# A change to a kernel

A Trainium2 kernel in raw Bass. Each change is traced through the code before it is run; then its result is given, and at the end why.

## The inputs

From the reference program:

~~~python
D_MODEL = 1024
BATCH = 1
SEQ = 256
DEPTH = 1
CHUNK = 64
Q_BLOCK = 128
MIX_WIDTH = D_MODEL
POOL_WIDTH = MIX_WIDTH // 2
POOL_WINDOWS = (2, 4, 8, 16)
POOL_GROUPS = len(POOL_WINDOWS)
POOL_GROUP_DIM = POOL_WIDTH // POOL_GROUPS
ATTN_WIDTH = MIX_WIDTH - POOL_WIDTH
DIFF_HEAD_DIM = 64
V_HEAD_DIM = 2 * DIFF_HEAD_DIM
N_DIFF_HEADS = ATTN_WIDTH // V_HEAD_DIM
IN_WIDTH = POOL_WIDTH + 3 * ATTN_WIDTH
D_FF = 2816
CONV_WIDTH = 3
ROPE_THETA = 10000.0
EPS = 1e-6
D_MIX = 2 * D_MODEL
SSD_WIDTH = D_MIX // 2
SSD_HEAD_DIM = 64
SSD_HEADS = SSD_WIDTH // SSD_HEAD_DIM
SSD_GROUPS = 2
SSD_STATE = 128
SSD_CONV = 4
SSD_XBC = SSD_WIDTH + 2 * SSD_GROUPS * SSD_STATE
ML_WIDTH = D_MIX - SSD_WIDTH
ML_HEADS = 8
ML_HEAD_DIM = ML_WIDTH // ML_HEADS
ML_CONV = 4
IN_COLS = (SSD_WIDTH + SSD_XBC + SSD_HEADS) + (4 * ML_WIDTH + 2 * ML_HEADS)
MOE_GROUPS = 4
EXPERTS_PER_GROUP = 8
N_EXPERTS = MOE_GROUPS * EXPERTS_PER_GROUP
TOP_K = 2
D_EXPERT = D_MODEL // 2
STAB_INIT = -1e30
def setup_inputs(seed=0):
    out = dict(first_inputs(seed))
    for name, value in second_inputs(seed + 1).items():
        if name != "x":
            out[name + "_2"] = value
    return out
def setup_inputs(seed=0):
    import zlib
    import numpy as np
    out = dict(_drawn_inputs(seed))
    spreads = {}
    factors = {'lambda_k2': 4.926,
     'conv_b': 2.695,
     'ml_conv_b_2': 3.43,
     'ml_i_bias_2': 64.0,
     'ml_norm_w_2': 12.517,
     'router_e_b_2': 24.151,
     'norm_f_w_2': 8.023,
     'lambda_q1': 3.803,
     'ssd_conv_b_2': 4.544,
     'ssd_norm_w_2': 4.34,
     'norm2_w_2': 3.085,
     'router_g_b_2': 5.183}
    for name, (base, spread) in spreads.items():
        noise = np.random.default_rng([zlib.crc32(name.encode()), seed]).standard_normal(out[name].shape)
        drawn = base * np.exp(spread * noise) if base else spread * noise
        out[name] = __import__('jax').numpy.asarray(drawn.astype(out[name].dtype))
    for name, factor in factors.items():
        out[name] = (out[name] * factor).astype(out[name].dtype)
    return out
~~~

## The kernel

This version passes the check below. Parts that the changes do not touch are left out, as marked.

~~~python
from contextlib import ExitStack
import numpy as np
import concourse.bass as bass
from concourse import mybir
P = 128
T = 2
S = 256
D = 1024
ALU = mybir.AluOpType
ACT = mybir.ActivationFunctionType
F32 = mybir.dt.float32
F32R = mybir.dt.float32r
I32 = mybir.dt.int32
AX = mybir.AxisListType.X
# ... lines 15 to 21 left out
NT = 5
# ... lines 23 to 37 left out
_at = 0
for _n, _k in BR_ROWS:
# ... lines 40 to 46 stand in the diff
for _n, _k in CN_COLS:
    CN[_n] = _at
    _at += _k
NCN = _at
# ... lines 51 to 53 left out
def constants():
    c = np.zeros((P, NCN), np.float32)
    i = np.arange(P)
# ... lines 57 to 63 stand in the diff
    c[:, CN["chm"]:CN["chm"] + 384] = np.concatenate([chm, 0 * chm, chm], 1)
    c[:, CN["invf"]:CN["invf"] + 32] = inv_freq()[None]
# ... lines 66 to 87 left out
HALF_C = ((0, 128), (128, 384))
def numbered(names):
# ... lines 90 to 95 stand in the diff
V_ROUTE = numbered(["h2l", "ge2", "mm", "units", "dm", "gates"])
A_ROUTE = numbered(["h2h", "ge2", "dm"])
P_ROUTE = numbered(["counts", "gates"])
HROW = numbered(["mix", "ffn", "n1", "n2"])
TOK0 = numbered(["q", "k", "v", "p", "z0", "z1", "v0", "v1", "o0", "o1", "wm0", "wm1", "we0", "we1"])
# ... lines 101 to 106 stand in the diff
CVT = numbered([("xbc", c, f) for c in range(6) for f in range(2)]
               + [(n, c, f) for c in range(4) for n in ("mq", "mk") for f in range(2)])
# ... lines 109 to 127 left out
PI = {n: i for i, n in enumerate(PIECES)}
# ... lines 129 to 137 left out
def piece_src(a, name):
# ... lines 139 to 149 left out
    if kind in ("z0", "z1", "v0", "v1", "o0", "o1"):
        c0 = {"z0": 0, "z1": 512, "v0": 4624, "v1": 5136, "o0": 5648, "o1": 6160}[kind]
# ... lines 152 to 155 left out
class Count:
    def __init__(self, sem):
        self.sem, self.n = sem, 0
    def up(self):
        self.n += 1
        return self.sem
def bc(ap, *shape):
    return ap.broadcast_to(list(shape))
def build(nc, a, out):
    ctx = ExitStack()
    with ctx:
        def sb(name, *shape, dt=F32):
            return ctx.enter_context(nc.sbuf_tensor(name, [P, *shape], dt))
        def sem(name):
            return ctx.enter_context(nc.semaphore("s_" + name))
# ... lines 171 to 173 left out
        HTH, HTL = sb("HTH", 8, S, dt=F32R), sb("HTL", 8, S, dt=F32R)
        MXH, MXL = sb("MXH", 8, S, dt=F32R), sb("MXL", 8, S, dt=F32R)
        wsh, wsl = sb("wsh", 288, dt=F32R), sb("wsl", 288, dt=F32R)
        cn = sb("cn", NCN)
        pt = sb("pt", NPT)
        br = sb("br", NBR)
        X = sb("X", T, D)
        H = sb("H", T, D)
# ... lines 182 to 187 stand in the diff
            n = int(np.prod(shape))
            v = BIG[:, at:at + n]
            if len(shape) == 2:
                v = v.rearrange("p (a b) -> p a b", a=shape[0])
            return v
# ... lines 193 to 199 stand in the diff
            return br[:, BR[name]:BR[name] + n]
        smat = [2]
        def small(n):
            v = sm[:, smat[0]:smat[0] + n]
            smat[0] += n
            assert smat[0] <= 400
            return v
        ss, rs = small(2), small(2)
        posf = small(2)
        lm = small(6)
        mx, nm, sums, rc, cc, esq = small(4), small(8), small(16), small(2), small(2), small(8)
# ... lines 211 to 220 stand in the diff
        IG = G[:, :, 16:24]
        ZZ, XBCT, XS, VV = big(0, T, D), big(2048, 12, S), big(5120, T, D), big(7168, T, D)
# ... lines 223 to 232 left out
        gb = big(9216, D)
        UB = [CV[:, 0:2, :], CV[:, 2:4, :]]
# ... lines 235 to 248 stand in the diff
        wr_raw = cvf[:, 0:288]
        RB = H[:, 1, :]
# ... lines 251 to 283 left out
        tri, ones = ux[:, 0:128], ux[:, 128:256]
# ... lines 285 to 292 left out
        d_x = [sem(f"d_x{t}") for t in range(T)]
        d_cn, d_cn2, d_pt, d_pos, d_br, d_pa, d_pw, d_gb, d_wsm, d_iota, d_wrt, d_gbf, d_out = (
# ... lines 295 to 324 stand in the diff
                if i >= RAW:
                    if is_whole(i - RAW):
                        e.wait_ge(p_used, i - RAW + 1)
# ... lines 328 to 388 left out
        def scalar(e):
            own = Count(own_a)
            def split(i):
                if i >= HL:
                    e.wait_ge(p_used, i - HL + 1 if not is_whole(i - HL) else i - 2 * HL + 1)
                e.wait_ge(d_raw[i % RAW], 16 * (i // RAW + 1))
                e.activation(WH[i % HL][:, :], raw[i % RAW][:, :], ACT.Copy).then_inc(a_wh, 1)
# ... lines 396 to 404 left out
            def columns(name, gname, k0, banks, dh):
                for j, w in enumerate(banks):
                    e.wait_ge(p_cols, COL[name, j])
                    for i in range(2):
                        k = k0 + 2 * j + i
                        e.activation(dh[:, 2 * j + i, :], bank[w][:, i * 256:(i + 1) * 256], ACT.Copy,
                                     scale=ptcol(gname, k)).then_inc(a_colh, 1)
# ... lines 412 to 503 left out
            for g in range(NG + 1):
                if g < NG:
                    split(PI["gate", g] + 2)
                    split(PI["val", g] + 2)
                    for f in range(2):
# ... lines 509 to 515 left out
                        for half in range(2):
                            c = 22 * half + j
                            e.activation(ub[:, half, :], bank[w][:, half * 256:half * 256 + 256], ACT.Identity,
                                         bias=ptcol("conv_b", c), scale=ptcol("conv_w", 88 + c)).then_inc(a_upi, 1)
# ... lines 520 to 532 left out
            def conv(kind, c, banks):
                cw, cb, n = (("ssd_conv_w_2", "ssd_conv_b_2", 12) if kind == "xbc"
                             else ("ml_conv_w_2", "ml_conv_b_2", 16))
                for f in range(2):
# ... lines 537 to 553 left out
                    e.wait_ge(v_cvt, k)
# ... lines 555 to 558 left out
            for c in range(6):
# ... lines 560 to 568 stand in the diff
            e.activation(LE, LE, ACT.Ln, bias=1.0).then_inc(a_ln, 1)
            e.activation(AV, brow("ssd_a_log_2", 16), ACT.Exp).then_inc(a_aexp, 1)
            def z_job(c):
                for kh in range(2):
                    split(PI[f"z{c}", kh] + 2)
                for t in range(T):
                    evac(f"z{c}", t, PI[f"z{c}", 1])
                    e.activation(ZZ[:, t, c * 512:(c + 1) * 512], bank[6 + t][:, :], ACT.Silu).then_inc(a_zs, 1)
            z_job(0)
            for t in range(T):
# ... lines 579 to 584 stand in the diff
                    k = 2 * g + t
                    e.wait_ge(v_gz, k + 1)
                    if k > 1:
                        e.wait_ge(a_gsq, k - 1)
                    e.activation(cvf[:, t * 512:(t + 1) * 512], XS[:, t, g * 512:(g + 1) * 512], ACT.Square,
                                 accum_out=gss[:, k:k + 1]).then_inc(a_gsq, 1)
            fill = [(n, kh) for n in ("v0", "v1", "o0", "o1") for kh in range(2)]
            for h in range(17):
                if h < 16:
# ... lines 594 to 600 stand in the diff
                    if kh:
                        c = int(n[1])
                        for t in range(T):
# ... lines 604 to 607 left out
                            else:
                                e.activation(OG[:, t, c * 512:(c + 1) * 512], bank[6 + t][:, :],
                                             ACT.Copy).then_inc(a_og, 1)
                if h == 9:
                    gated_squares(0)
                elif h == 13:
# ... lines 614 to 622 stand in the diff
                if h > 1:
                    e.wait_ge(p_mlv, h - 1)
                e.activation(ST[h % 2], bank[MLY[h]][:, 0:384], ACT.Copy).then_inc(a_stc, 1)
            def centre_squares(g):
                for t in range(T):
                    e.wait_ge(v_cen, 2 * g + t + 1)
# ... lines 629 to 634 left out
            for h in range(8):
# ... lines 636 to 646 left out
                    split(PI["wm1", 1] + 2)
# ... lines 648 to 660 stand in the diff
                    columns("ml0", "ml_norm_w_2", 0, (0, 2), HTH[:, 0:4, :])
# ... lines 662 to 758 left out
        def vector(e):
            own = Count(own_v)
            def split(i):
                e.wait_ge(a_wh, splits_before(i) + 1)
                r, h, l = raw[i % RAW][:, :], WH[i % HL], WL[i % HL]
                e.tensor_tensor(l[:, :], r, h[:, :].bitcast(F32), ALU.subtract).then_inc(v_wl, 1)
# ... lines 765 to 772 left out
            def columns(name, gname, k0, banks, dh, dl):
                for j, w in enumerate(banks):
                    e.wait_ge(a_colh, 2 * COL[name, j])
                    for i in range(2):
                        m = e.scalar_tensor_tensor(out=dl[:, 2 * j + i, :], in0=bank[w][:, i * 256:(i + 1) * 256],
                                                   scalar=ptcol(gname, k0 + 2 * j + i),
                                                   in1=dh[:, 2 * j + i, :].bitcast(F32), op0=ALU.mult,
                                                   op1=ALU.subtract)
                    m.then_inc(v_coll, 1)
# ... lines 782 to 799 left out
                e.tensor_scalar(ang[:, t, :], const("invf", 32), posf[:, t:t + 1], None,
                                ALU.mult).then_inc(own.up(), 1)
# ... lines 802 to 902 left out
            sv = sums.rearrange("p (h c) -> p c h", c=4)[:, 0:2, :]
# ... lines 904 to 969 left out
            def conv(kind, c, banks):
                cw, n = ("ssd_conv_w_2", 12) if kind == "xbc" else ("ml_conv_w_2", 16)
                for f in range(2):
# ... lines 973 to 988 left out
                    if kind != "xbc":
# ... lines 990 to 992 left out
                        e.scalar_tensor_tensor(out=dst, in0=u2, scalar=1.0, in1=u, op0=ALU.add,
                                               op1=ALU.mult).then_inc(v_qk, 1)
            for c in range(6):
                if c == 3:
                    e.wait_ge(a_whs, 1)
                    e.tensor_tensor(wsl[:, 0:256], ws_raw, wsh[:, 0:256].bitcast(F32),
                                    ALU.subtract).then_inc(v_wsl, 1)
# ... lines 1000 to 1006 stand in the diff
            e.wait_ge(a_ln, 1)
            e.scalar_tensor_tensor(out=DTv, in0=G[:, :, 0:16], scalar=0.0, in1=LE[:, :, 0:16], op0=ALU.max,
                                   op1=ALU.add).then_inc(own.up(), 1)
            e.scalar_tensor_tensor(out=LF, in0=G[:, :, 24:32], scalar=0.0, in1=LE[:, :, 24:32], op0=ALU.min,
                                   op1=ALU.subtract).then_inc(v_lf, 1)
            e.wait_ge(a_aexp, 1)
            e.tensor_scalar(AV, AV, -1.0, None, ALU.mult).then_inc(own.up(), 1)
            e.wait_ge(own.sem, own.n)
            e.tensor_tensor(ADT, DTv, bc(AV.unsqueeze(1), P, T, 16), ALU.mult).then_inc(v_adt, 1)
            for kh in range(2):
                split(PI["z0", kh] + 2)
# ... lines 1018 to 1030 stand in the diff
                    e.wait_ge(g_xsd, 2)
                    e.wait_ge(a_zs, 4)
                for t in range(T):
                    yv, zv = XS[:, t, g * 512:(g + 1) * 512], ZZ[:, t, g * 512:(g + 1) * 512]
                    e.tensor_tensor(yv, bank[2 * t + g][:, :], yv, ALU.add).then_inc(own.up(), 1)
                    e.wait_ge(own.sem, own.n)
                    e.tensor_tensor(yv, yv, zv, ALU.mult).then_inc(v_gz, 1)
            def group_norm(g):
                e.wait_ge(a_gsq, 2 * g + 2)
                mean_eps(grs[:, 2 * g:2 * g + 2], gss[:, 2 * g:2 * g + 2], 512).then_inc(v_ms, 1)
                e.wait_ge(g_rstd, RSTD[f"ssd{g}"])
                for t in range(T):
                    yv = XS[:, t, g * 512:(g + 1) * 512]
                    e.tensor_scalar(yv, yv, grs[:, 2 * g + t:2 * g + t + 1], None, ALU.mult).then_inc(v_gn, 1)
            fill = [(n, kh) for n in ("v0", "v1", "o0", "o1") for kh in range(2)]
            e.wait_ge(v_cbv, 2)
# ... lines 1047 to 1055 stand in the diff
                    group_norm(0)
                elif h == 13:
# ... lines 1058 to 1074 stand in the diff
                e.wait_ge(a_emx, 2 * h + 2)
                for t, (c0, c1) in enumerate(HALF_C):
                    m = e.tensor_tensor_reduce(DDi[:, c0:c1], bank[MLS[h]][:, c0:c1], DDi[:, c0:c1], KS, 0.0, ALU.mult,
                                               ALU.add, den[:, t, h:h + 1])
                    if t:
                        m.then_inc(v_sv, 1)
            def x_add(name, t, w, c, piece):
                xv = X[:, t, c * 512:(c + 1) * 512]
# ... lines 1083 to 1089 stand in the diff
                e.wait_ge(own.sem, own.n)
                e.wait_ge(a_nexp, g + 1)
                e.tensor_tensor(d4, d4, n4, ALU.max).then_inc(own.up(), 1)
                e.wait_ge(own.sem, own.n)
                e.reciprocal(d4, d4).then_inc(own.up(), 1)
# ... lines 1095 to 1120 left out
            def gate_heads(g):
# ... lines 1122 to 1125 left out
                for t in range(T):
                    yv = heads4(YM, t, g)
                    e.wait_ge(own.sem, own.n - 1 + t)
                    e.scalar_tensor_tensor(out=yv, in0=yv, scalar=0.5,
                                           in1=bc(va[:, 2 * t + g, :].unsqueeze(2), P, 4, 128), op0=ALU.mult,
# ... lines 1131 to 1141 stand in the diff
                if h == 4:
                    split(PI["wm0", 0] + 2)
# ... lines 1144 to 1249 left out
            lo, hi = (bc(const(n, NT).unsqueeze(1), P, 32, NT) for n in ("lo", "hi"))
# ... lines 1251 to 1324 left out
            og, ig = (bc(v.unsqueeze(1), P, NT, 32) for v in (off, inc))
# ... lines 1326 to 1422 left out
            for t in range(T):
                e.wait_ge(g_rstd, RSTD["out", t])
# ... lines 1425 to 1431 stand in the diff
            def row_powers(name):
# ... lines 1433 to 1436 left out
            for t in range(T):
                power(orr[:, 4 * t:4 * t + 4], RSTD["attn", t])
# ... lines 1439 to 1476 stand in the diff
                power(va[:, 2 * t + 1, :], RSTD["ml1", t])
            row_powers("n2")
            e.wait_ge(p_cols, COL["ml1", 1])
            for v in YACC:
                e.memset(v, 0.0).then_inc(g_yz, 1)
            row_powers("out")
        def tensor(e):
            def three(out_, ah, al, bh, bl, start, stop):
                e.matmul(out_, ah, bh, start=start, stop=False)
                e.matmul(out_, ah, bl, start=False, stop=False)
                return e.matmul(out_, al, bh, start=False, stop=stop)
# ... lines 1488 to 1497 left out
            def columns(src, banks, ready, free=()):
                for t in range(T):
                    e.wait_ge(ready[t][0], ready[t][1])
                    for j, w in enumerate(banks):
                        if t == 0 and free:
                            e.wait_ge(free[j][0], free[j][1])
                        for i in range(2):
                            m = e.transpose(bank[w][:, i * 256 + t * 128:i * 256 + (t + 1) * 128],
                                            src[:, t, (2 * j + i) * 128:(2 * j + i + 1) * 128], ident)
                        if t:
                            m.then_inc(p_cols, 1)
# ... lines 1509 to 1513 left out
            def tok_half(lh, ll, i, kh, banks, free=(), tok0=False, cols=None, ready=None, between=None):
                wh, wl = piece(i, 4)
                for t in range(T):
                    if free:
                        e.wait_ge(free[t][0], free[t][1])
                    for k in range(4):
                        if t == 0:
                            col_ready(cols, 4 * kh + k)
                        if ready and t == 0:
                            e.wait_ge(*ready[k])
                        ts = slice(t * 128, (t + 1) * 128)
                        p = three(bank[banks[t]][:, :], lh[:, 4 * kh + k, ts], ll[:, 4 * kh + k, ts], wh[:, k, :],
                                  wl[:, k, :], kh == 0 and k == 0, kh == 1 and k == 3)
                    if t:
                        p.then_inc(p_used, 1)
                    elif tok0:
                        p.then_inc(p_tok0, 1)
                    if t == 0 and between:
                        between()
            def feature_tiles(i, banks, c, free, half, between=None, cols=None):
                wh, wl = piece(i, 8)
                for f in range(2):
                    if free:
                        e.wait_ge(free[f][0], free[f][1])
                    for k in range(8):
                        if f == 0:
                            col_ready(cols, k)
                        fs = slice(f * 128, (f + 1) * 128)
                        p = three(bank[banks[f]][:, c:c + 256], wh[:, k, fs], wl[:, k, fs], HTH[:, k, :],
                                  HTL[:, k, :], k == 0, k == 7)
                    if f:
                        p.then_inc(p_used, 1)
                    elif half:
                        p.then_inc(p_ft0, 1)
                    if f == 0 and between:
                        between()
# ... lines 1550 to 1578 left out
            def av(h):
                at, vh, oc = AT[:, (h % 2) * 384:(h % 2) * 384 + 384], VV[:, :, h * 128:(h + 1) * 128], slice(
# ... lines 1581 to 1641 left out
            for g in range(NG + 1):
                if g < NG:
                    ws = (4, 5) if g % 2 else (6, 7)
                    feature_tiles(PI["gate", g], ws, 0,
                                  ((v_upt, 2 * g - 3), (v_upt, 2 * g - 2)) if g > 1 else (), False,
                                  cols=None if g else "ffn")
                    feature_tiles(PI["val", g], ws, 256, (), True)
                if g:
                    wh, wl = piece(PI["down", g - 1], 2)
                    for f in range(2):
                        j, s = 2 * (g - 1) + f, 2 * ((g - 1) % 2) + f
                        e.wait_ge(v_mxl, j + 1)
                        for t in range(T):
                            for hf in range(2):
                                ts, hs = slice(t * 128, (t + 1) * 128), slice(hf * 512, (hf + 1) * 512)
                                p = three(bank[2 * t + hf][:, :], MXH[:, s, ts], MXL[:, s, ts], wh[:, f, hs],
                                          wl[:, f, hs], j == 0, j == FF - 1)
                    p.then_inc(p_used, 1)
# ... lines 1660 to 1696 stand in the diff
                        e.wait_ge(a_xsc, b + 1)
                    else:
                        e.wait_ge(v_cbv, b + 1)
                    for k in range(4):
# ... lines 1701 to 1720 stand in the diff
                e.wait_ge(v_ww, h + 1)
                e.matmul(bank[hb][:, hc:hc + 64], ee[:, 0:128], xd0, start=True, stop=True)
                e.matmul(bank[2 + hb][:, hc:hc + 64], ee[:, 128:256], xd0, start=True, stop=False)
                e.matmul(bank[2 + hb][:, hc:hc + 64], ee[:, 256:384], xd1, start=False, stop=True).then_inc(p_y, 1)
# ... lines 1725 to 1727 left out
            for h in range(17):
                if h < 16:
                    ssd_seg(h)
                if h % 2 == 0 and h < 16:
                    n, kh = fill[h // 2]
                    tok_half(HTH, HTL, PI[n, kh], kh, (6, 7), () if kh else fill_free[n], tok0=kh)
                if h:
                    ssd_y(h - 1)
# ... lines 1736 to 1753 stand in the diff
                if h == 0:
                    e.wait_ge(v_coll, COL["ssd1", 1])
                elif h == 7:
                    e.wait_ge(v_sv, 7)
                else:
                    e.wait_ge(a_stc, h)
                e.wait_ge(v_qk, 4 * (h // 2) + 4)
                e.matmul(b[:, 0:128], q[:, 0:128], k[:, 0:128], start=True, stop=True)
# ... lines 1762 to 1768 stand in the diff
                for j in range(3):
                    m = e.transpose(bank[MLY[h]][:, j * 128:(j + 1) * 128], DD[h % 2][:, j * 128:(j + 1) * 128],
                                    ident)
                m.then_inc(p_mlT, 1)
# ... lines 1773 to 1781 left out
            def cvt_free(kind, c):
                k = CVT[kind, c, 0]
                return (v_cvt, k - 2), (v_cvt, k - 1)
# ... lines 1785 to 1791 stand in the diff
                ml_s(h)
# ... lines 1793 to 1947 left out
    cn, pool_a = constants()
# ... lines 1949 to 1972 left out
~~~

## The check

Each version is built for the chip and then run in the instruction-level simulator with its race detector on. The run must end, and the outputs must be finite and agree with the reference within bounds. A version can fail by a data race, a semaphore race, a deadlock, NaN or inf, wrong values, a read of memory that it has not written, or a refusal by the build. The simulator fills memory that was never written with NaN and refuses most reads of bytes that still belong to an earlier tile. The race detector takes semaphore waits and drains, with what follows from them, as order. Queue order serves between TensorE's matmuls and transposes, except in the row-tile case below; on another engine it does not order a compute instruction's write after an earlier compute instruction's read, whatever the distance. It also counts as data races, when nothing orders them, two engines on one PSUM bank and 32-partition quadrant, reads included; two matmuls from different row tiles of one tiling mode into one bank and quadrant; and two Pool instructions in which different Q7 cores both read or both write the same 16 partitions, the cores being counted from each operand's start partition. A wait on an engine's compute instruction covers its earlier compute instructions. Most reads of SBUF or PSUM bytes last written under another tensor's name are refused, padding included.

## Change 1, to the kernel above

~~~diff
--- before.py
+++ after.py
@@ -40,7 +40,7 @@
     BR[_n] = _at
     _at += _k
 NBR = _at
-CN_COLS = [("ident", 128), ("mh", 8), ("invf", 32), ("iota", 36), ("chm", 384), ("ux", 384), ("slt", 128), ("neg", 384), ("lo", NT), ("hi", NT),
+CN_COLS = [("ident", 128), ("mh", 8), ("invf", 32), ("iota", 36), ("chm", 384), ("ux", 384), ("esel", 24), ("neg", 384), ("lo", NT), ("hi", NT),
            ("up1", 1), ("slot", NT), ("ecode", 32 * NT), ("tcode", 32 * NT)]
 CN = {}
 _at = 0
@@ -57,7 +57,9 @@
     tri = (i[:, None] <= i[None, :]).astype(np.float32)
     c[:, CN["ident"]:CN["ident"] + 128] = np.eye(P)
     c[:, CN["ux"]:CN["ux"] + 384] = np.concatenate([tri, np.ones((P, P)), tri], 1)
-    c[:, CN["slt"]:CN["slt"] + 128] = i[:, None] > i[None, :]
+    for h in range(24):
+        for part in range(2):
+            c[(16 * part + h if h < 16 else 16 + 8 * part + h), CN["esel"] + h] = 1.0
     neg = np.where(i[None, :] > i[:, None], NEG, 0.0)
     c[:, CN["neg"]:CN["neg"] + 384] = np.concatenate([neg, 0 * neg, neg], 1)
     chm = np.where(i[None, :] // 64 > i[:, None] // 64, NEG, 0.0)
@@ -90,6 +92,9 @@
     return {n: i + 1 for i, n in enumerate(names)}
 COL = numbered([(s, j) for s in ("mix", "attn", "ffn", "n1", "ssd0", "ssd1", "ml0", "ml1", "n2")
                 for j in range(4 if s in ("mix", "ffn", "n1", "n2") else 2)])
+P_CUM = numbered(["sums", "turned", "max"])
+V_CUM = numbered(["bias", "rows", "max", "nmx"])
+A_CUM = numbered(["sel", "ident", "neg", "rows"])
 RSTD = numbered([(s, t) for s in ("mix", "attn", "ffn", "fin", "n1") for t in range(T)] + ["ssd0", "ssd1"]
                 + [(s, t) for s in ("ml0", "ml1", "n2", "out") for t in range(T)])
 SQ = numbered([(s, t) for s in ("mix", "ffn", "fin", "n1", "n2", "out") for t in range(T)])
@@ -101,6 +106,7 @@
 MLS = [4, 5, 4, 5, 4, 5, 4, 4]
 MLY = [5, 4, 5, 4, 5, 4, 5, 5]
 MIXB = [2, 3, 5, 7]
+SPB = {1: 0, 2: 4}
 GATB = [7, 0, 1, 2, 3, 4, 5, 6] * 2
 FT0 = numbered([("up", g) for g in range(NG)] + [("xbc", c) for c in range(6)]
                + [(n, c) for c in range(4) for n in ("mq", "mk")])
@@ -182,6 +188,7 @@
         TMP = sb("TMP", 2, 512)
         CV = sb("CV", 4, S)
         sm = sb("sm", 400)
+        RND = sb("RND", 792, dt=F32R)
         BIG = sb("BIG", 11264)
         bank = [ctx.enter_context(nc.psum_tensor(f"bank{i}", [P, 512], F32)) for i in range(8)]
         def big(at, *shape):
@@ -193,7 +200,7 @@
         cvf = CV[:, :, :].rearrange("p a b -> p (a b)")
         def const(name, n, at=0):
             return cn[:, CN[name] + at:CN[name] + at + n]
-        ident, slt, ux = const("ident", 128), const("slt", 128), const("ux", 384)
+        ident, ux = const("ident", 128), const("ux", 384)
         def ptcol(name, i=0, n=1):
             return pt[:, PT[name] + i:PT[name] + i + n]
         def brow(name, n):
@@ -211,10 +218,10 @@
         os_, orr = small(8), small(8)
         G = small(64).rearrange("p (t c) -> p t c", t=T)
         LE = small(64).rearrange("p (t c) -> p t c", t=T)
-        DTv, LF = (small(n).rearrange("p (t c) -> p t c", t=T) for n in (32, 16))
-        AV, ADT = small(16), small(32).rearrange("p (t c) -> p t c", t=T)
+        DTv, AL = (small(n).rearrange("p (t c) -> p t c", t=T) for n in (32, 48))
+        AV, ADT, LF = small(16), AL[:, :, 0:16], AL[:, :, 16:24]
         gss, grs = small(4), small(4)
-        mmx, nmx, den = (small(16).rearrange("p (t h) -> p t h", t=T) for _ in range(3))
+        nmt, nmx, den = (small(16).rearrange("p (t h) -> p t h", t=T) for _ in range(3))
         mu, va = (small(16).rearrange("p (b h) -> p b h", b=4) for _ in range(2))
         TBI = small(4).bitcast(I32)
         gs = [small(1) for _ in range(2)]
@@ -235,14 +242,15 @@
         ws_raw = big(10240, 256)
         CB = TMP[:, :, 0:384]
         XDT = H
-        LA = [big(9216 + 384 * i, 384) for i in range(2)]
+        CS, csn, RW, rv = (big(9216 + at, 2, n) for at, n in ((0, 24), (48, 16), (80, 48), (176, 8)))
+        RWr = RW.bitcast(F32R)
+        cmax = BIG[0:8, 9408:9664]
+        rowsT, esel, ident_r, neg_r = RND[0:48, 0:256], RND[0:48, 256:280], RND[:, 280:408], RND[:, 408:792]
         EE = [big(9216 + 768 + 384 * i, 384) for i in range(3)]
         OG = XBCT[:, 0:8, :].rearrange("p (t a) b -> p t (a b)", t=T)
         QKT = big(9216, 8, S)
-        RR = [big(2048 + 2048 + 384 * i, 384) for i in range(2)]
         DD = [big(384 * i, 384) for i in range(2)]
         ST = [big(768 + 384 * i, 384) for i in range(2)]
-        DG = big(4864, 256)
         YM = XS
         gbf = H[:, 0, :]
         iota = big(10240, NS)
@@ -295,30 +303,30 @@
             sem("d_" + n) for n in ("cn", "cn2", "pt", "pos", "br", "pa", "pw", "gb", "wsm", "iota", "wrt", "gbf",
                                     "out"))
         d_raw = [sem(f"d_raw{i}") for i in range(RAW)]
-        p_used, p_cols, p_tok0, p_rt, p_score, p_pmean, p_pmix, p_prob, p_av, p_ft0, p_sp, p_spT, p_cb, p_xsT = (
+        p_used, p_cols, p_tok0, p_rt, p_score, p_pmean, p_pmix, p_prob, p_av, p_ft0, p_sp, p_spT, p_cb, p_xsT, p_cum = (
             sem("p_" + n) for n in ("used", "cols", "tok0", "rt", "score", "pmean", "pmix", "prob", "av", "ft0", "sp",
-                                    "spT", "cb", "xsT"))
+                                    "spT", "cb", "xsT", "cum"))
         p_seg, p_y, p_mld, p_mls, p_mlT, p_mlv, p_route, p_gat, p_selT, p_hidT, p_back = (
             sem("p_" + n) for n in ("seg", "y", "mld", "mls", "mlT", "mlv", "route", "gat", "selT", "hidT", "back"))
         a_wh, a_sq, a_h1, a_mask, a_colh, a_rot, a_vcp, a_pcp, a_rtc, a_lam, a_ex, a_atc, a_pmc, a_pmh, a_osq, a_upi, a_sil, \
             a_uph = (sem("a_" + n) for n in ("wh", "sq", "h1", "mask", "colh", "rot", "vcp", "pcp", "rtc", "lam", "ex", "atc",
                                              "pmc", "pmh", "osq", "upi", "sil", "uph"))
         a_cvi, a_cvs, a_cth, a_whs, a_sptv, a_ln, a_aexp, a_zs, a_xsc, a_sege, a_vv, a_og, a_gsq, a_emx, a_stc, a_ogt, \
-            a_nexp, a_csq = (sem("a_" + n) for n in ("cvi", "cvs", "cth", "whs", "sptv", "ln", "aexp", "zs", "xsc",
-                                                     "sege", "vv", "og", "gsq", "emx", "stc", "ogt", "nexp", "csq"))
+            a_nexp, a_csq, a_cum = (sem("a_" + n) for n in ("cvi", "cvs", "cth", "whs", "sptv", "ln", "aexp", "zs", "xsc",
+                                                     "sege", "vv", "og", "gsq", "emx", "stc", "ogt", "nexp", "csq", "cum"))
         a_route, a_xst, a_selT, a_xch, a_sg, a_hih, a_tmpc, a_yh = (
             sem("a_" + n) for n in ("route", "xst", "selT", "xch", "sg", "hih", "tmpc", "yh"))
         v_wl, v_ms, v_h0, v_coll, v_ang, v_ropm, v_rope, v_lam, v_nm, v_rec, v_sm, v_pml, v_ors, v_on, \
             v_xadd, v_upg, v_upt, v_upm, v_mxl, v_fx = (
                 sem("v_" + n) for n in ("wl", "ms", "h0", "coll", "ang", "ropm", "rope", "lam", "nm", "rec",
                                         "sm", "pml", "ors", "on", "xadd", "upg", "upt", "upm", "mxl", "fx"))
-        v_cvt, v_qk, v_wsl, v_gv, v_lem, v_lf, v_adt, v_cbv, v_xd, v_ww, v_gz, v_gn, v_dd, v_nmx, v_sv, v_ymd, v_cen, \
+        v_cvt, v_qk, v_wsl, v_gv, v_lem, v_lf, v_adt, v_cbv, v_xd, v_ww, v_gz, v_gn, v_cum, v_sv, v_ymd, v_cen, \
             v_gh, v_xa = (sem("v_" + n) for n in ("cvt", "qk", "wsl", "gv", "lem", "lf", "adt", "cbv", "xd", "ww",
-                                                  "gz", "gn", "dd", "nmx", "sv", "ymd", "cen", "gh", "xa"))
+                                                  "gz", "gn", "cum", "sv", "ymd", "cen", "gh", "xa"))
         v_route, v_sel, v_xst, v_gm, v_xc, v_gs, v_hid, v_hil, v_yg, v_yl, v_fo = (
             sem("v_" + n) for n in ("route", "sel", "xst", "gm", "xc", "gs", "hid", "hil", "yg", "yl", "fo"))
-        g_rstd, g_la, g_xsd, g_mr, g_yz = (sem("g_" + n) for n in ("rstd", "la", "xsd", "mr", "yz"))
-        own_v, own_a, own_g = (sem("own_" + n) for n in "vag")
+        g_rstd, g_xsd, g_yz = (sem("g_" + n) for n in ("rstd", "xsd", "yz"))
+        own_v, own_a = (sem("own_" + n) for n in "va")
         s_join = sem("join")
         def sync(e):
             def load_piece(i, src):
@@ -560,9 +568,10 @@
                 if c == 3:
                     e.wait_ge(d_wsm, 16)
                     e.activation(wsh[:, 0:256], ws_raw, ACT.Copy).then_inc(a_whs, 1)
+                if c == 5:
+                    e.wait_ge(p_sp, 1)
+                    e.activation(TMP[0:32, 0, 0:256], bank[0][0:32, 0:256], ACT.Copy).then_inc(a_sptv, 1)
                 conv("xbc", c, (6, 7) if c % 2 else (4, 5))
-            e.wait_ge(p_sp, 1)
-            e.activation(TMP[0:32, 0, 0:256], bank[4][0:32, 0:256], ACT.Copy).then_inc(a_sptv, 1)
             e.wait_ge(v_lem, 1)
             e.activation(LE, LE, ACT.Exp, scale=-1.0).then_inc(own.up(), 1)
             e.wait_ge(own.sem, own.n)
@@ -579,6 +588,13 @@
                 for b in range(2):
                     e.wait_ge(p_xsT, 2 * t + b + 1)
                     e.activation(XS[:, t, b * 512:(b + 1) * 512], bank[4 + b][:, :], ACT.Copy).then_inc(a_xsc, 1)
+            e.wait_ge(p_cb, 2)
+            e.wait_ge(d_cn2, 16)
+            e.activation(esel, cn[0:48, CN["esel"]:CN["esel"] + 24], ACT.Copy).then_inc(a_cum, 1)
+            e.activation(ident_r, ident, ACT.Copy).then_inc(a_cum, 1)
+            e.activation(neg_r, const("neg", 384), ACT.Copy).then_inc(a_cum, 1)
+            e.wait_ge(p_cum, P_CUM["turned"])
+            e.activation(rowsT, bank[1][0:48, 0:256], ACT.Copy).then_inc(a_cum, 1)
             z_job(1)
             def gated_squares(g):
                 for t in range(T):
@@ -594,7 +610,12 @@
                     e.wait_ge(p_seg, h + 1)
                     if h > 2:
                         e.wait_ge(p_y, h - 2)
-                    e.activation(EE[h % 3], bank[4 + h % 2][:, 0:384], ACT.Exp).then_inc(a_sege, 1)
+                    if h == 0:
+                        e.wait_ge(v_cum, V_CUM["bias"])
+                    b = bank[4 + h % 2]
+                    e.activation(EE[h % 3][:, 0:256], b[:, 0:256], ACT.Exp, bias=csn[:, 0, h:h + 1])
+                    e.activation(EE[h % 3][:, 256:384], b[:, 128:256], ACT.Exp,
+                                 bias=csn[:, 1, h:h + 1]).then_inc(a_sege, 1)
                 if h % 2 == 0 and h < 16:
                     n, kh = fill[h // 2]
                     split(PI[n, kh] + 2)
@@ -614,9 +635,13 @@
                     columns("ssd0", "ssd_norm_w_2", 0, (4, 5), MXH[:, 0:4, :])
             gated_squares(1)
             def ml_exp(h):
-                e.wait_ge(v_nmx, h + 1)
+                e.wait_ge(p_mld, h + 1)
+                if h == 0:
+                    e.wait_ge(v_cum, V_CUM["nmx"])
+                if h > 1:
+                    e.wait_ge(p_mlT, h - 1)
                 for t, (c0, c1) in enumerate(HALF_C):
-                    e.activation(DD[h % 2][:, c0:c1], DD[h % 2][:, c0:c1], ACT.Exp,
+                    e.activation(DD[h % 2][:, c0:c1], bank[4 + h % 2][:, c0:c1], ACT.Exp,
                                  bias=nmx[:, t, h:h + 1]).then_inc(a_emx, 1)
             def ml_turned(h):
                 e.wait_ge(p_mlT, h + 1)
@@ -648,13 +673,13 @@
                 if h > 5:
                     ml_turned(h)
                 if h == 7:
-                    e.activation(nmx[:, :, 4:8], nmx[:, :, 4:8], ACT.Exp).then_inc(a_nexp, 1)
+                    e.activation(nmt[:, :, 4:8], nmt[:, :, 4:8], ACT.Exp).then_inc(a_nexp, 1)
                     centre_squares(1)
                 if h == 3:
                     e.wait_ge(a_og, 4)
                     e.activation(OG, OG, ACT.Tanh, scale=0.5).then_inc(a_ogt, 1)
                 elif h == 4:
-                    e.activation(nmx[:, :, 0:4], nmx[:, :, 0:4], ACT.Exp).then_inc(a_nexp, 1)
+                    e.activation(nmt[:, :, 0:4], nmt[:, :, 0:4], ACT.Exp).then_inc(a_nexp, 1)
                 elif h == 5:
                     centre_squares(0)
                 elif h == 6:
@@ -1000,7 +1025,7 @@
                 conv("xbc", c, (6, 7) if c % 2 else (4, 5))
             e.wait_ge(p_spT, 1)
             for t in range(T):
-                e.tensor_tensor(G[:, t, :], bank[5][:, t * 64:t * 64 + 32], brow("ssd_dt_bias_2", 32),
+                e.tensor_tensor(G[:, t, :], bank[1][:, t * 64:t * 64 + 32], brow("ssd_dt_bias_2", 32),
                                 ALU.add).then_inc(v_gv, 1)
             e.wait_ge(v_gv, 2)
             e.scalar_tensor_tensor(out=LE, in0=G, scalar=-1.0, in1=G, op0=ALU.mult, op1=ALU.max).then_inc(v_lem, 1)
@@ -1018,13 +1043,28 @@
             for g in range(2):
                 e.wait_ge(p_cb, g + 1)
                 e.tensor_tensor(CB[:, g, :], bank[4 + g][:, 0:384], ux, ALU.mult).then_inc(v_cbv, 1)
+            e.wait_ge(p_cum, P_CUM["sums"])
+            e.tensor_copy(CS, bank[0][:, 0:48].rearrange("p (t c) -> p t c", t=T)).then_inc(own.up(), 1)
+            e.wait_ge(own.sem, own.n)
+            e.tensor_scalar(csn, CS[:, :, 0:16], -1.0, None, ALU.mult).then_inc(v_cum, 1)
+            e.tensor_tensor(rv, IG, CS[:, :, 16:24], ALU.subtract).then_inc(own.up(), 1)
+            e.tensor_copy(RWr[:, :, 0:16], CS[:, :, 0:16]).then_inc(own.up(), 1)
+            e.wait_ge(own.sem, own.n - 1)
+            e.tensor_copy(RWr[:, :, 32:40], rv).then_inc(own.up(), 1)
+            e.wait_ge(own.sem, own.n - 1)
+            e.tensor_tensor(RWr[:, :, 16:32], CS[:, :, 0:16], RW[:, :, 0:16], ALU.subtract)
+            e.wait_ge(own.sem, own.n)
+            e.tensor_tensor(RWr[:, :, 40:48], rv, RW[:, :, 32:40], ALU.subtract).then_inc(v_cum, 1)
             e.wait_ge(a_xsc, 4)
             for t in range(T):
                 e.tensor_tensor(XDT[:, t, :].rearrange("p (h c) -> p h c", h=16),
                                 XS[:, t, :].rearrange("p (h c) -> p h c", h=16),
                                 bc(DTv[:, t, :].unsqueeze(2), P, 16, 64), ALU.mult).then_inc(v_xd, 1)
-            for kh in range(2):
-                split(PI["z1", kh] + 2)
+            split(PI["z1", 0] + 2)
+            e.wait_ge(p_cum, P_CUM["turned"])
+            e.tensor_tensor_scan(cmax, bc(ones[0:8, 0:1], 8, 256), bank[2][0:8, 0:256], -3.0e38, ALU.mult,
+                                 ALU.max).then_inc(v_cum, 1)
+            split(PI["z1", 1] + 2)
             def gated(g):
                 e.wait_ge(p_y, 8 * g + 8)
                 if g == 0:
@@ -1047,9 +1087,16 @@
             for h in range(17):
                 if h < 16:
                     e.wait_ge(a_sege, h + 1)
-                    e.tensor_tensor(EE[h % 3], EE[h % 3], CB[:, h // 8, :], ALU.mult).then_inc(v_ww, 1)
+                    e.scalar_tensor_tensor(out=EE[h % 3], in0=EE[h % 3], scalar=1.0, in1=CB[:, h // 8, :],
+                                           op0=ALU.min, op1=ALU.mult).then_inc(v_ww, 1)
                 if h % 2 == 0 and h < 16:
                     split(PI[fill[h // 2]] + 2)
+                if h == 2:
+                    e.wait_ge(p_cum, P_CUM["max"])
+                    e.tensor_scalar(nmx, bank[3][:, 0:16].rearrange("p (t c) -> p t c", t=T), -1.0, None,
+                                    ALU.mult).then_inc(own.up(), 1)
+                    e.wait_ge(own.sem, own.n)
+                    e.tensor_tensor(nmt, nmx, CS[:, :, 16:24], ALU.subtract).then_inc(v_cum, 1)
                 if h == 9:
                     gated(0)
                 elif h == 11:
@@ -1058,17 +1105,6 @@
                     columns("ssd0", "ssd_norm_w_2", 0, (4, 5), MXH[:, 0:4, :], MXL[:, 0:4, :])
             gated(1)
             group_norm(1)
-            def ml_max(h):
-                DDi = DD[h % 2]
-                e.wait_ge(p_mld, h + 1)
-                if h > 1:
-                    e.wait_ge(p_mlT, h - 1)
-                e.tensor_tensor(DDi, bank[4 + h % 2][:, 0:384], const("neg", 384), ALU.add).then_inc(v_dd, 1)
-                e.wait_ge(v_dd, h + 1)
-                e.reduce_max(mmx[:, 0, h:h + 1], DDi[:, 0:128], AX)
-                e.reduce_max(mmx[:, 1, h:h + 1], DDi[:, 128:384], AX).then_inc(own.up(), 1)
-                e.wait_ge(own.sem, own.n)
-                e.tensor_scalar(nmx[:, :, h:h + 1], mmx[:, :, h:h + 1], -1.0, None, ALU.mult).then_inc(v_nmx, 1)
             def ml_sums(h):
                 DDi = DD[h % 2]
                 e.wait_ge(p_mls, h + 1)
@@ -1083,7 +1119,7 @@
                 evac(name, t, piece)
                 e.tensor_tensor(xv, bank[w][:, :], xv, ALU.add).then_inc(v_xa, 1)
             def divide(g):
-                d4, n4 = den[:, :, 4 * g:4 * g + 4], nmx[:, :, 4 * g:4 * g + 4]
+                d4, n4 = den[:, :, 4 * g:4 * g + 4], nmt[:, :, 4 * g:4 * g + 4]
                 e.wait_ge(v_sv, 4 * g + 4)
                 e.scalar_tensor_tensor(out=d4, in0=d4, scalar=-1.0, in1=d4, op0=ALU.mult,
                                        op1=ALU.max).then_inc(own.up(), 1)
@@ -1131,11 +1167,8 @@
                                            op1=ALU.mult).then_inc(v_gh, 1)
             conv("mq", 0, (6, 7))
             conv("mk", 0, (6, 7))
-            ml_max(0)
             columns("ssd1", "ssd_norm_w_2", 4, (5, 4), MXH[:, 4:8, :], MXL[:, 4:8, :])
             for h in range(8):
-                if h < 7:
-                    ml_max(h + 1)
                 ml_sums(h)
                 if h < 6:
                     conv("mk" if h % 2 else "mq", h // 2 + 1, (6, 7))
@@ -1425,7 +1458,6 @@
                 e.scalar_tensor_tensor(out=X[:, t, :], in0=X[:, t, :], scalar=rs[:, t:t + 1], in1=gbf, op0=ALU.mult,
                                        op1=ALU.mult).then_inc(v_fo, 1)
         def gpsimd(e):
-            own = Count(own_g)
             def power(v, k):
                 e.wait_ge(v_ms, k)
                 e.tensor_tensor(v, v, const("mh", v.shape[1]), ALU.pow).then_inc(g_rstd, 1)
@@ -1439,38 +1471,12 @@
             row_powers("ffn")
             row_powers("fin")
             row_powers("n1")
-            e.wait_ge(v_adt, 1)
-            for h in range(16):
-                la = LA[h % 2]
-                if h > 1:
-                    e.wait_ge(p_seg, h - 1)
-                for t in range(T):
-                    e.tensor_scalar(la[:, t * 128:(t + 1) * 128], slt, ADT[:, t, h:h + 1], None, ALU.mult)
-                e.tensor_scalar(la[:, 256:384], ux[:, 128:256], ADT[:, 1, h:h + 1], None, ALU.mult).then_inc(g_la, 1)
-                if h == 1:
-                    e.wait_ge(v_xd, 2)
-                    for t in range(T):
-                        xs = XS[:, t, :].rearrange("p (h c) -> p h c", h=16)
-                        e.tensor_tensor(xs, xs, bc(brow("ssd_d_2", 16).unsqueeze(2), P, 16, 64),
-                                        ALU.mult).then_inc(g_xsd, 1)
-                elif h == 11:
-                    power(grs[:, 0:2], RSTD["ssd0"])
+            e.wait_ge(v_xd, 2)
+            for t in range(T):
+                xs = XS[:, t, :].rearrange("p (h c) -> p h c", h=16)
+                e.tensor_tensor(xs, xs, bc(brow("ssd_d_2", 16).unsqueeze(2), P, 16, 64), ALU.mult).then_inc(g_xsd, 1)
+            power(grs[:, 0:2], RSTD["ssd0"])
             power(grs[:, 2:4], RSTD["ssd1"])
-            def ml_r(h):
-                R = RR[h % 2]
-                if h > 1:
-                    e.wait_ge(p_mld, h - 1)
-                for t in range(T):
-                    r, d = R[:, t * 128:(t + 1) * 128], DG[:, t * 128:(t + 1) * 128]
-                    e.tensor_scalar(r, slt, LF[:, t, h:h + 1], None, ALU.mult).then_inc(own.up(), 1)
-                    if h:
-                        e.wait_ge(own.sem, own.n - 4)
-                    e.tensor_scalar(d, ident, IG[:, t, h:h + 1], None, ALU.mult).then_inc(own.up(), 1)
-                    e.wait_ge(own.sem, own.n)
-                    e.tensor_tensor(r, r, d, ALU.add).then_inc(own.up(), 1)
-                e.tensor_scalar(R[:, 256:384], ux[:, 128:256], LF[:, 1, h:h + 1], None, ALU.mult).then_inc(g_mr, 1)
-            for h in range(8):
-                ml_r(h)
             for t in range(T):
                 power(va[:, 2 * t, :], RSTD["ml0", t])
             for t in range(T):
@@ -1660,37 +1666,54 @@
             warm(36, 7)
             norm_columns("n1", (4, 5, 6, 7))
             warm(8, 0)
-            for c in range(6):
-                k = CVT["xbc", c, 0]
-                feature_tiles(PI["xbc", c], (6, 7) if c % 2 else (4, 5), 0,
-                              ((v_cvt, k - 4), (v_cvt, k - 3)) if c > 1 else (), True, cols=None if c else "n1")
             def small_proj(n, k):
                 h, l = (v[:, 0:8 * n].rearrange("p (k n) -> p k n", k=8) for v in (wsh, wsl))
                 e.wait_ge(v_wsl, k)
                 for i in range(8):
                     if k == 2:
                         col_ready("n2", i)
-                    m = three(bank[4][0:n, 0:256], h[:, i, :], l[:, i, :], HTH[:, i, :], HTL[:, i, :], i == 0, i == 7)
+                    m = three(bank[SPB[k]][0:n, 0:256], h[:, i, :], l[:, i, :], HTH[:, i, :], HTL[:, i, :], i == 0,
+                              i == 7)
                 m.then_inc(p_sp, 1)
             def small_turn(n, k):
                 e.wait_ge(a_sptv, k)
                 for t in range(T):
-                    m = e.transpose(bank[5][:, t * 64:t * 64 + n], TMP[0:n, k - 1, t * 128:(t + 1) * 128],
+                    m = e.transpose(bank[SPB[k] + 1][:, t * 64:t * 64 + n], TMP[0:n, k - 1, t * 128:(t + 1) * 128],
                                     ident[0:n, 0:n])
                 m.then_inc(p_spT, 1)
-            e.wait_ge(v_cvt, CVT["xbc", 4, 1])
-            small_proj(32, 1)
+            for c in range(6):
+                if c == 5:
+                    small_proj(32, 1)
+                k = CVT["xbc", c, 0]
+                feature_tiles(PI["xbc", c], (6, 7) if c % 2 else (4, 5), 0,
+                              ((v_cvt, k - 4), (v_cvt, k - 3)) if c > 1 else (), True, cols=None if c else "n1")
             small_turn(32, 1)
             tok_half(HTH, HTL, PI["z0", 0], 0, (6, 7), ((v_cvt, CVT["xbc", 5, 0]), (v_cvt, CVT["xbc", 5, 1])))
             tok_half(HTH, HTL, PI["z0", 1], 1, (6, 7), tok0=True)
             e.wait_ge(a_cvs, 12)
             for g in range(2):
                 bt_, ct = XBCT[:, 8 + g, :], XBCT[:, 10 + g, :]
-                if g:
-                    e.wait_ge(v_gv, 2)
                 e.matmul(bank[4 + g][:, 0:256], bt_[:, 0:128], ct, start=True, stop=True)
                 e.matmul(bank[4 + g][:, 256:384], bt_[:, 128:256], ct[:, 128:256], start=True,
                          stop=True).then_inc(p_cb, 1)
+            e.wait_ge(v_lf, 1)
+            e.wait_ge(v_adt, 1)
+            bs = bank[0]
+            e.matmul(bs[:, 0:24], tri, AL[:, 0, :], start=True, stop=True)
+            e.matmul(bs[:, 24:48], ones, AL[:, 0, :], start=True, stop=False)
+            e.matmul(bs[:, 24:48], tri, AL[:, 1, :], start=False, stop=True).then_inc(p_cum, 1)
+            def turn_rows():
+                e.wait_ge(v_cum, V_CUM["rows"])
+                for t in range(T):
+                    ts = slice(t * 128, (t + 1) * 128)
+                    e.transpose(bank[1][0:48, ts], RW[:, t, :], ident)
+                    m = e.transpose(bank[2][0:8, ts], rv[:, t, :], ident)
+                m.then_inc(p_cum, 1)
+            def turn_max():
+                e.wait_ge(v_cum, V_CUM["max"])
+                for t in range(T):
+                    m = e.transpose(bank[3][:, 8 * t:8 * t + 8], cmax[:, t * 128:(t + 1) * 128], ident[0:8, 0:8])
+                m.then_inc(p_cum, 1)
             for t in range(T):
                 for b in range(2):
                     if t:
@@ -1701,20 +1724,19 @@
                         m = e.transpose(bank[4 + b][:, k * 128:(k + 1) * 128],
                                         XBCT[:, 4 * b + k, t * 128:(t + 1) * 128], ident)
                     m.then_inc(p_xsT, 1)
-            tok_half(HTH, HTL, PI["z1", 0], 0, (6, 7), ((a_zs, 1), (a_zs, 2)))
-            tok_half(HTH, HTL, PI["z1", 1], 1, (6, 7), tok0=True)
+            tok_half(HTH, HTL, PI["z1", 0], 0, (6, 7), ((a_zs, 1), (a_zs, 2)), between=turn_rows)
+            tok_half(HTH, HTL, PI["z1", 1], 1, (6, 7), tok0=True, between=turn_max)
+            e.wait_ge(a_cum, A_CUM["rows"])
+            def row_of(k):
+                return esel[:, k:k + 1].broadcast_to([48, 128])
             def ssd_seg(h):
-                la, b = LA[h % 2], bank[4 + h % 2]
                 if h < 2:
                     e.wait_ge(a_xsc, 3 + h)
                 elif h > 13:
                     e.wait_ge(v_coll, COL["ssd0", h - 14])
                 else:
                     e.wait_ge(a_sege, h - 1)
-                e.wait_ge(g_la, h + 1)
-                e.matmul(b[:, 0:256], la[:, 0:128], ux[:, 0:256], start=True, stop=False)
-                e.matmul(b[:, 128:256], la[:, 256:384], ux[:, 0:128], start=False, stop=True)
-                e.matmul(b[:, 256:384], la[:, 128:256], ux[:, 0:128], start=True, stop=True).then_inc(p_seg, 1)
+                e.matmul(bank[4 + h % 2][:, 0:256], row_of(h), rowsT, start=True, stop=True).then_inc(p_seg, 1)
             def ssd_y(h):
                 hb, hc, ee = h // 8, (h % 8) * 64, EE[h % 3]
                 xd0, xd1 = XDT[:, 0, h * 64:(h + 1) * 64], XDT[:, 1, h * 64:(h + 1) * 64]
@@ -1736,18 +1758,16 @@
                 if h == 13:
                     columns(XS[:, :, 0:512], (4, 5), ((v_gn, 1), (v_gn, 2)), ((a_sege, 13), (a_sege, 14)))
             def ml_d(h):
-                R, b = RR[h % 2], bank[4 + h % 2]
+                b = bank[4 + h % 2]
                 if h == 0:
                     e.wait_ge(a_sege, 15)
                 elif h == 1:
                     e.wait_ge(v_coll, COL["ssd1", 0])
                 else:
                     e.wait_ge(v_sv, h - 1)
-                e.wait_ge(g_mr, h + 1)
-                e.matmul(b[:, 0:128], ux[:, 0:128], R[:, 0:128], start=True, stop=True)
-                e.matmul(b[:, 128:256], ux[:, 128:256], R[:, 0:128], start=True, stop=False)
-                e.matmul(b[:, 128:256], ux[:, 0:128], R[:, 256:384], start=False, stop=True)
-                e.matmul(b[:, 256:384], ux[:, 0:128], R[:, 128:256], start=True, stop=True).then_inc(p_mld, 1)
+                e.matmul(b[:, 0:384], ident_r, neg_r, start=True, stop=False)
+                e.matmul(b[:, 0:128], row_of(16 + h), rowsT[:, 0:128], start=False, stop=False)
+                e.matmul(b[:, 128:384], row_of(16 + h), rowsT, start=False, stop=True).then_inc(p_mld, 1)
             def ml_s(h):
                 b, s = bank[MLS[h]], 4 * ((h // 2) % 2) + h % 2
                 q, k = QKT[:, s, :], QKT[:, s + 2, :]
@@ -1762,7 +1782,7 @@
                 e.matmul(b[:, 128:384], q[:, 128:256], k, start=True, stop=True).then_inc(p_mls, 1)
             def ml_y(h):
                 if h < 7:
-                    e.wait_ge(v_dd, h + 2)
+                    e.wait_ge(a_emx, 2 * h + 4)
                 else:
                     e.wait_ge(a_stc, 7)
                 e.wait_ge(v_sv, h + 1)
@@ -1785,7 +1805,7 @@
             conv("mq", 0, ((a_og, 3), (a_og, 4)))
             conv("mk", 0, cvt_free("mk", 0))
             ml_d(0)
-            columns(XS[:, :, 512:1024], (5, 4), ((v_gn, 3), (v_gn, 4)), ((a_sege, 16), (v_dd, 1)))
+            columns(XS[:, :, 512:1024], (5, 4), ((v_gn, 3), (v_gn, 4)), ((a_sege, 16), (a_emx, 2)))
             for h in range(8):
                 if h < 7:
                     ml_d(h + 1)
~~~

### Trace

1. The diff in order.
   - CN_COLS: `slt` (128) becomes `esel` (24); `constants()` fills it.
   - Tables P_CUM, V_CUM, A_CUM, SPB are added.
   - `RND` is added, 792 fp32r columns (3168 bytes), and `cn` shrinks by 416 bytes.
   - `ADT` and `LF` become slices of `AL`; `mmx` goes and `nmt` comes.
   - `LA`, `RR`, `DG` go; `CS`, `csn`, `RW`, `rv`, `cmax` are laid in BIG from 9216.
   - Semaphores p_cum, a_cum, v_cum arrive; g_la, g_mr, v_dd, v_nmx, own_g go.
   - ScalarE: the bank 0 copy moves to c == 5, four a_cum copies are added, biased Exps replace the old Exp, and `ml_exp` reads PSUM.
   - VectorE: G comes from bank 1. A cumulative block, a scan, a min before CB, and nmx/nmt at h == 2 are added; `ml_max` goes.
   - Pool: the LA and RR loops go.
   - TensorE: the first small_proj moves to bank 0 and its small_turn to bank 1, and cumulative matmuls, turn_rows, turn_max and one-matmul `ssd_seg` come in. `ml_d` becomes three matmuls, and waits in ml_y and the ssd1 columns change.

2. Constants and layout. For h < 16 `esel` marks rows h and 16+h; for h = 16..23 it marks 16+h = 32..39 and 24+h = 40..47. RW holds cs high 0:16, cs low 16:32, rv high 32:40, rv low 40:48, so they match. BIG: CS 9216..9264, csn ..9296, RW ..9392, rv ..9408, cmax 9408..9664, EE from 9984. No overlap. The small allocations were 32+16+16+32 = 96 and are now 32+48+16 = 96, so the assert still holds. The SBUF growth is 2752 bytes; the total cannot be formed.

3. SSD mathematics. `tri` gives the inclusive sum of tile 0; `ones` plus `tri` gives tile 1. The second start=True, on columns 24:48, clears written-bits over bank 0, but the PSUM page says data stays, and columns 0:24 take no more adds. `row_of(h)` broadcasts cs_l to all partitions and the bias csn adds -cs_s. Columns 256:384 reuse PSUM 128:256 with csn[:,1], which is source tile 1 against target tile 1. That is correct.

4. Could the masked half overflow? For s > l the exponent is positive and Exp may give inf. `scalar=1.0, ... op0=ALU.min, op1=ALU.mult` turns it into 1 before the multiplication with CB, whose masked entries are finite zeros. No inf × 0 arises. An inf may stand briefly in EE, but the matmul reads EE only after v_ww.

5. ML mathematics. The old maximum was F_t + max over s ≤ t of (i_s - F_s). Now rv = i - F, the scan computes max(1·state, rv), nmx = -cmax, and nmt = nmx - F = -m. ml_exp gives exp(rv_s + neg - cmax_t), the same exponent. divide and the a_nexp Exps use nmt, which nothing else reads as a bias. The high part is rounded to fp32r and the remainder kept, so the broadcast loses little.

6. Accumulation in ml_d. ident_r/neg_r starts 0:384, then 0:128 and 128:384 add with start=False; widths are 128 and 256. All start at row 0, with K = 128 then K = 48, so these are not two row tiles of one mode. Columns 0:128 never see a stop=True of their own, and neither did those of the old `ssd_seg`, in a version that passes the check; the page says last_mm has no observable effect on hardware. It closes.

7. Vector block, with own at n after CS. rv is n+1, high cs n+2. `wait_ge(own.sem, own.n - 1)` covers rv; high rv is n+3. The next wait, n+2, covers high cs before the low cs subtraction. The wait at n+3 covers high rv before the last subtraction. v_cum: csn 1, rows 2, scan 3, nmt 4, matching V_CUM. p_cum 1, 2, 3 and a_cum 1..4 match too, one engine each.

8. Banks 0 to 3.
   - Bank 0: small_proj, read under a_sptv, which small_turn waits for before the sums overwrite it.
   - Bank 1: G is read before the vector reaches `rows`, then turn_rows writes it; ScalarE reads it and TensorE waits a_cum 4.
   - Bank 2: the scan reads it; ssd_y(0) writes it after v_ww 1, later on the vector than the scan.
   - Bank 3: nmx is read at h == 2; ssd_y(8) writes it after v_ww 9.

   Each is ordered.

9. Removed waits on banks 4 and 5. CB matmuls lost `v_cvt` of xbc 4 and `v_gv`. `e.wait_ge(a_cvs, 12)` stands before them, and each Silu follows `e.wait_ge(v_cvt, k)`, so the readers of banks 4/5 are done. G no longer uses bank 5.

10. Does the earlier TMP write clash with conv 5? The conv body is left out. CB later overwrites TMP on the vector after p_spT, so that side is ordered; no printed conv line names TMP.

11. Reuse of 9216 by QKT. conv mq 0 writes QKT on VectorE. csn reads end under a_sege 16, which the vector waits for at h = 15. RW, rv and cmax reads end under p_cum 2 and 3, also waited for. The vector's own CS read at h == 2 is covered by the own.sem waits in gated(0).

12. DD over ZZ. DD[0] is BIG 0:384 and DD[1] 384:768, inside ZZ t = 0. ScalarE now writes them first, where VectorE did. `gated_squares(1)` stands before, waiting v_gz 3 and 4, after every ZZ read. For h > 1, p_mlT h-1 frees DD from ml_y(h-2).

13. ML banks. y(0) goes to bank 5 after d(1): a_emx 4 is exp(1). s(3) goes to bank 5 after a_stc 3, which implies y(2), which waited a_emx 8, exp(3). y(6) waits a_emx 16, exp(7); y(7) waits a_stc 7; s(7) uses bank 4 after v_sv 7. No conflict.

14. Deadlock around z1. turn_rows needs v_cum 2, reached with p_cum 1 alone. ScalarE waits for `turned` before z_job(1), and its z_job(0) has already split two pieces ahead. The vector runs one z1 split, then the scan; turn_max needs only that scan. No cycle if pieces stand in that order, which the +2 offset suggests; the list is left out.

15. Deadlock in the ML loop. ml_y(h) now waits for exp(h+1) and the ssd1 columns for exp(0), both on ScalarE. This needs ml_exp(h+1) before ml_turned(h), and ml_exp(0) before the ssd1 columns on ScalarE. Those call lines are left out. The printed lines close no cycle; this stays the residual risk.

16. Pool and constants. xs is scaled after v_xd 2, so XDT's reads are done; gated(0) still waits g_xsd 2. Pool no longer owes g_la or g_mr, and every printed wait on them is gone. ScalarE waits d_cn2 before esel and neg, and TensorE takes all three copies under a_cum 4. All 48 rows of rowsT are written first.

17. Weighing. No printed line gives a fault. The riskiest new access is ScalarE writing DD over ZZ, closed by `e.wait_ge(v_gz, k + 1)` in gated_squares(1). The main open risk is the ScalarE call order of step 15, a deadlock if it were wrong. The forecast is that the version passes.

Verdict before the run: it passes the check (chance of passing: 77 in 100).

### Result

The version produced NaN or inf.

~~~text
NonfiniteError: dt.float32@bank5_set:[[512, 128], [1, 256]]_acted has 688 nonfinite elements, 2.099609375%
~~~

## Trying a fix

Step 4 names the place but wrongly lets it pass: an inf inside EE is already the failure. `bank5_set` with 256 columns, `_acted`, matches the first biased Exp of an odd head, reading `b[:, 0:256]`; 688 of its 128 × 256 results are not finite. Partition s and column l hold cs_l - cs_s. For s > l this is a positive sum of decays, and far from the diagonal it passes the range of fp32 Exp. The new broadcast set this off; the `min` comes after the Exp. The second Exp, on `b[:, 128:256]`, has the same slip. The repair must keep masked exponents from overflowing beforehand; this one makes them negative. Source tile 0 needs columns 128:256 unmasked while source tile 1 needs them masked, so the latter takes columns 256:384. With `neg_r[:, 0:128]` stationary and `ident_r` moving, the product is neg transposed, which masks exactly s > l.

~~~diff
--- before.py
+++ after.py
@@ -615,5 +615,5 @@
                     b = bank[4 + h % 2]
                     e.activation(EE[h % 3][:, 0:256], b[:, 0:256], ACT.Exp, bias=csn[:, 0, h:h + 1])
-                    e.activation(EE[h % 3][:, 256:384], b[:, 128:256], ACT.Exp,
+                    e.activation(EE[h % 3][:, 256:384], b[:, 256:384], ACT.Exp,
                                  bias=csn[:, 1, h:h + 1]).then_inc(a_sege, 1)
                 if h % 2 == 0 and h < 16:
@@ -1737,5 +1737,9 @@
                 else:
                     e.wait_ge(a_sege, h - 1)
-                e.matmul(bank[4 + h % 2][:, 0:256], row_of(h), rowsT, start=True, stop=True).then_inc(p_seg, 1)
+                b = bank[4 + h % 2]
+                e.matmul(b[:, 256:384], row_of(h), rowsT[:, 128:256], start=True, stop=False)
+                e.matmul(b[:, 256:384], neg_r[:, 0:128], ident_r, start=False, stop=True)
+                e.matmul(b[:, 0:256], row_of(h), rowsT, start=True, stop=False)
+                e.matmul(b[:, 0:128], neg_r[:, 0:128], ident_r, start=False, stop=True).then_inc(p_seg, 1)
             def ssd_y(h):
                 hb, hc, ee = h // 8, (h % 8) * 64, EE[h % 3]
~~~

Both diagonal blocks reach Exp masked, and the block from tile 0 to tile 1 has only nonpositive exponents, up to rounding. The group on 256:384 ends before the second start clears the bank's bits, and its data stays. `a_cum` 4 covers `neg_r` and `ident_r`; the bank waits and the count of `p_seg` are unchanged, and no space is added. The value of NEG is not printed. The ScalarE call order of step 15 may still hide a deadlock. Chance of passing: 76 in 100.

The patched version passed the check.

The pass confirms that masking before the Exp removes the nonfinite result on these inputs, and no deadlock from step 15 appeared. The message prints no column offset, so its shape also fits the second Exp of `ml_exp` for an odd head, on columns 128:384 of bank 5; the patch leaves that Exp and `ml_d` as they were, so the pass rules it out. The patched version was not run on a chip. It cures the fault and adds no semaphore wait. It gives up the one-matmul `ssd_seg`, now four matmuls per head. The two halves of the mask were not tested apart. The later `ALU.min` stays, though masked exponents no longer need it.

## Why change 1 failed

The check rejects a nonfinite ScalarE result on the way, even where later code would discard it. Before the change, `slt` times `ADT` through `tri` summed over s < k ≤ l: empty for l < s, so the Exp gave 1.

On a chip, inf or a huge value would become 1 in the min and then be multiplied by a finite masked zero. By the code's arithmetic only the checker objects.

The trace in hindsight. Step 4 found the exact event, "An inf may stand briefly in EE", and closed it because the matmul reads `EE` only after `v_ww`. That argument concerns the final values. It assumed without checking that an intermediate inf is allowed, though the check names "NaN or inf" as a failure beside its separate demand that the outputs be finite.

The signs are printed: `e.tensor_scalar(AV, AV, -1.0, None, ALU.mult)` and `ADT` as the product with `DTv`. The step never estimated how large cs_l - cs_s grows over 128 positions, nor asked what the removed matmuls had kept out of the exponent.

Step 17 then said "No printed line gives a fault", which is false, since the two biased Exp lines are printed. It left this risk out and ranked the ScalarE call order first; the patched version ran to its end with that order unchanged. The recounts of 2752 bytes, the 96 small columns and the semaphore values hold.

To carry over. When a decay exp(cs_l - cs_s) is factored into a row and a bias, check the exponent's sign and size in the masked half. Where it can overflow under a check that rejects inf on the way, the clamp or mask must come before the Exp; a clamp after it is too late.
